# A change to a kernel

A Trainium2 kernel in raw Bass. Each change is traced through the code before it is run; then its result is given, and at the end why.

## The inputs

From the reference program:

~~~python
D_MODEL = 1024
BATCH = 1
SEQ = 128
DEPTH = 2
DEC_BATCH = 1
DEC_SEQ = 512
PAST_LEN = 128
GRID_W = 64
N_MIXERS = 2
N_DA = (DEPTH + 1) // 2
N_ML = DEPTH // 2
DA_HEADS = 8
DA_DK = 64
DA_DV = 2 * DA_DK
DA_QK = DA_HEADS * 2 * DA_DK
DA_V = DA_HEADS * DA_DV
ML_HEADS = 4
ML_DK = D_MODEL // 2 // ML_HEADS
ML_DV = D_MODEL // ML_HEADS
ML_QK = ML_HEADS * ML_DK
ML_V = ML_HEADS * ML_DV
ML_GATES = 2 * 2 * ML_HEADS
ML_IN = 2 * ML_QK + 2 * ML_V + ML_GATES
ML_CHUNK = 64
CONV_W = 3
D_FF = 2816
Q_BLOCK = 128
ROPE_THETA = 10000.0
ALPHA = (2 * DEPTH) ** 0.25
BETA = (8 * DEPTH) ** -0.25
EPS = 1e-5
kernel_name = 'hybrid_diffattn_mlstm_dit_step'
~~~

The reference program's inputs, by name, type and shape:

~~~text
x_prompt: float32 [1, 128, 1024]
x_sample: float32 [1, 512, 1024]
c: float32 [1, 1024]
cache_k: float32 [1, 1, 128, 8, 2, 64]
cache_v: float32 [1, 1, 128, 8, 128]
state_C: float32 [1, 1, 2, 4, 128, 256]
state_n: float32 [1, 1, 2, 4, 128]
state_m: float32 [1, 1, 2, 4]
c_ctx: float32 [1024]
ada_w: float32 [2, 1024, 6144]
ada_b: float32 [2, 6144]
ln_g: float32 [2, 2, 1024]
ln_b: float32 [2, 2, 1024]
da_w_qkv: float32 [1, 1024, 3072]
da_lam: float32 [1, 4, 64]
da_subln: float32 [1, 128]
da_w_o: float32 [1, 1024, 1024]
ml_w_in: float32 [1, 1024, 3088]
ml_conv_w: float32 [1, 3, 1024]
ml_conv_b: float32 [1, 1024]
ml_b_gate: float32 [1, 16]
ml_norm_w: float32 [1, 4, 256]
ml_w_out: float32 [1, 1024, 1024]
ffn_w_up: float32 [2, 1024, 5632]
ffn_conv_w: float32 [2, 3, 5632]
ffn_conv_b: float32 [2, 5632]
ffn_w_down: float32 [2, 2816, 1024]
~~~

## The kernel

This version passes the check below. Parts that the changes do not touch are left out, as marked.

~~~python
import math
from contextlib import ExitStack
import numpy as np
import concourse.bass as bass
from concourse import mybir
F32 = mybir.dt.float32
F32R = mybir.dt.float32r
ALU = mybir.AluOpType
ACT = mybir.ActivationFunctionType
AX = mybir.AxisListType
P = 128
D = 1024
KT = D // P
CTX, LAT = 128, 512
PAST = 128
C0, L0 = 1, CTX + 2
TP = 644
HALF = TP // 2
DFF = 2816
GH = DFF // P // 2
WMAX = GH * P
DA_HEADS, DK = 8, 64
ML_HEADS, MDK, MDV = 4, 128, 256
GRID_W = 64
DEPTH = 2
ALPHA = (2 * DEPTH) ** 0.25
EPS = 1e-5
LAM_INIT = 0.8 - 0.6 * math.exp(-0.3 * 0)
QSCALE = DK ** -0.5
KSCALE = MDK ** -0.5
NMOD = 6 * KT
AS = KT
NA = DEPTH * NMOD // AS
BUILD = 3
V_ADAB = 0
V_LNG = V_ADAB + DEPTH * NMOD
V_LNB = V_LNG + DEPTH * 2 * KT
V_FCW = V_LNB + DEPTH * 2 * KT
V_FCB = V_FCW + DEPTH * 2 * 3 * 2 * GH
V_MCW = V_FCB + DEPTH * 2 * 2 * GH
V_MCB = V_MCW + 3 * KT
V_SUB = V_MCB + KT
V_MNW = V_SUB + 1
V_N0 = V_MNW + KT
V_M0 = V_N0 + 2 * ML_HEADS
V_BG = V_M0 + 2 * ML_HEADS
V_LAM = V_BG + 16
V_COND = V_LAM + 4 * DK
NV = V_COND + 2 * KT
U_QKV = 0
U_WO = U_QKV + 3 * DA_HEADS
U_FFN0 = U_WO + KT
U_MLIN = U_FFN0 + 2 * (2 * GH + KT)
U_MLOUT = U_MLIN + 6 * ML_HEADS
U_FFN1 = U_MLOUT + KT
U_END = U_FFN1 + 2 * (2 * GH + KT)
MCOP = 3 * DA_HEADS + 4 * GH
PIECES = ((0, 0, L0 - 1, 0, 0), (0, L0 - 1, HALF, L0 - 1, 1), (1, 0, HALF, HALF, 1))
SPANS = ((C0, C0 + CTX, 0), (L0, L0 + LAT, 1))
def hybrid_step(nc, a, o):
    ctx = ExitStack()
    with ctx:
        def sb(name, shape, dt=F32, scope=ctx):
            return scope.enter_context(nc.sbuf_tensor(name, shape, dt))
        def ps(name, shape, scope=ctx):
            return scope.enter_context(nc.psum_tensor(name, shape, F32))
        def sem(name):
            return ctx.enter_context(nc.semaphore(name))
        X = sb("X", [P, KT, TP])
        Hh = sb("Hh", [P, KT, TP], F32R)
        Hl = sb("Hl", [P, KT, TP], F32R)
        wraw = [sb(f"wraw{k}", [P, WMAX]) for k in range(2)]
        whi = [sb(f"whi{k}", [P, WMAX], F32R) for k in range(2)]
        wlo = [sb(f"wlo{k}", [P, WMAX], F32R) for k in range(2)]
# ... lines 75 to 77 left out
        mean_w = sb("mean_w", [P, P])
        cond = sb("cond", [P, KT, 2])
        mods = sb("mods", [P, DEPTH * NMOD, 2])
        la = sb("la", [P, KT, 2])
        lb = sb("lb", [P, KT, 2])
        xa = sb("xa", [P, KT])
        xb = sb("xb", [P, KT])
        nst = sb("nst", [P, 2, ML_HEADS])
        mst = sb("mst", [P, 2, ML_HEADS])
        sx = sb("sx", [P, TP + 2])
        ss = sb("ss", [P, TP])
        rs = sb("rs", [P, 2, HALF])
        h32t = sb("h32t", [P, 2, TP])
        h32 = [h32t[:, k, :] for k in range(2)]
        with ExitStack() as s:
            sq = sb("sq", [P, KT, TP], F32, s)
        with ExitStack() as s:
            Gh = sb("Gh", [P, GH, TP], F32R, s)
            Gl = sb("Gl", [P, GH, TP], F32R, s)
            fus = [sb(f"fus{k}", [P, TP + 2], F32, s) for k in range(2)]
            fcv = [sb(f"fcv{k}", [P, TP], F32, s) for k in range(2)]
            fsg = sb("fsg", [P, TP], F32, s)
            fpr = sb("fpr", [P, TP], F32, s)
        with ExitStack() as s:
            awr = [sb(f"awr{k}", [P, 2, 512], F32, s) for k in range(AS)]
            ahi = [sb(f"ahi{k}", [P, 2, 512], F32R, s) for k in range(AS // 2)]
            alo = [sb(f"alo{k}", [P, 2, 512], F32R, s) for k in range(AS // 2)]
# ... lines 105 to 107 left out
        with ExitStack() as s:
# ... lines 109 to 112 left out
            KW = TP - 2 + PAST
# ... lines 114 to 145 left out
            c0 = sb("c0", [P, 2, MDV], F32, s)
# ... lines 147 to 158 left out
            gt = sb("gt", [P, 5, 16], F32, s)
# ... lines 160 to 168 left out
        pj = [ps(f"pj{k}", [P, 2, 512]) for k in range(1)]
        with ExitStack() as s:
            pj.append(ps("pj1", [P, 2, 512], s))
            st_mu = ps("st_mu", [P, 2, 512], s)
            st_va = ps("st_va", [P, 2, 512], s)
# ... lines 174 to 188 left out
        w_hi, w_lo = sem("w_hi"), sem("w_lo")
        tile_done = sem("tile_done")
        pj_copied = sem("pj_copied")
        pj_added = sem("pj_added")
# ... lines 193 to 197 left out
        cond_hi, cond_ready, ones_ready = sem("cond_hi"), sem("cond_ready"), sem("ones_ready")
        h32_ready, h_hi, h_ready = sem("h32_ready"), sem("h_hi"), sem("h_ready")
        o_ready, x_ready = sem("o_ready"), sem("x_ready")
        sx_ready, mu_done, d_ready, sq_ready, ss_ready, va_done, sd_ready = (
            sem(n) for n in ("sx_ready", "mu_done", "d_ready", "sq_ready", "ss_ready", "va_done", "sd_ready"))
        conv_ready, silu_ready, prod_ready, g_hi, g_ready = (
            sem(n) for n in ("conv_ready", "silu_ready", "prod_ready", "g_hi", "g_ready"))
        out_done, y_ready = sem("out_done"), sem("y_ready")
# ... lines 206 to 227 left out
        def loop(eng, n, body):
            with eng.Fori(0, n) as i:
                body(i)
# ... lines 231 to 243 left out
                def body(i):
                    for k in range(AS):
                        sp.wait_ge(aw_lo[k % 2], AS // 2 * i + k // 2 + 1)
                        sp.dma_start(awr[k][:, :, :].rearrange("p a n -> p (a n)"), w[bass.ds(AS * i + AS + k, 1)].rearrange(
                            "a p n -> p (a n)")).then_inc(aw_landed[k], 16)
                loop(sp, NA - 1, body)
            def load_run(w, base, n, width, at=0):
                def body(i):
                    for k in range(2):
                        load(w[bass.ds(2 * i + k + at, 1)].rearrange("a p n -> p (a n)"), base // 2 + i, k, width)
# ... lines 254 to 285 left out
        def _(pool):
            nc.gpsimd.memset(ones[:, :], 1.0)
            nc.gpsimd.memset(mean_w[:, :], 1.0 / D).then_inc(ones_ready, 1)
            def split_run(base, n, width):
                def body(i):
                    for k in range(2):
                        pool.wait_ge(w_hi, base + 2 * i + k + 1)
                        nc.gpsimd.tensor_tensor(wlo[k][:, 0:width], wraw[k][:, 0:width],
                                                whi[k][:, 0:width].bitcast(F32), ALU.subtract).then_inc(w_lo, 1)
                loop(pool, n // 2, body)
            def modulation(i):
                for k in range(0, AS, 2):
                    pool.wait_ge(aw_hi, AS * i + k + 1)
                    nc.gpsimd.tensor_tensor(alo[k % 4][:, :, :], awr[k][:, :, :], ahi[k % 4][:, :, :].bitcast(F32),
                                            ALU.subtract).then_inc(aw_lo[0], 1)
            loop(pool, NA, modulation)
            def split_ffn(base):
                for half in range(2):
                    b = base + half * (2 * GH + KT)
                    split_run(b + 2 * (1 - half), 2 * GH - 2 * (1 - half), D)
                    split_run(b + 2 * GH, KT, WMAX)
            def output_lo(src, h_inst):
                def body(j):
                    pool.wait_ge(h_hi, KT * h_inst + j + 1)
                    lo, x, hi = (t[:, bass.ds(j, 1), :].rearrange("p a t -> p (a t)") for t in (Hl, src, Hh))
                    nc.gpsimd.tensor_tensor(lo, x, hi.bitcast(F32), ALU.subtract).then_inc(o_ready, 1)
                loop(pool, KT, body)
            def residual(n):
                for j in range(KT):
                    pool.wait_ge(h32_ready, KT * (n + 1) + j + 1)
                    nc.gpsimd.tensor_scalar(X[:, j, :], X[:, j, :], xa[:, j:j + 1], xb[:, j:j + 1], ALU.mult,
                                            ALU.add).then_inc(x_ready, 1)
            split_run(U_QKV, 3 * DA_HEADS + 2, D)
            output_lo(O32, 1)
            split_run(U_WO + 2, KT, D)
            residual(0)
            split_ffn(U_FFN0)
            split_run(U_MLIN, 2, D)
            residual(1)
            split_run(U_MLIN + 2, 6 * ML_HEADS, D)
            output_lo(O32m, 4)
            split_run(U_MLOUT + 2, KT, D)
            residual(2)
            split_ffn(U_FFN1)
        @block.tensor
        def _(pe):
            mm = nc.tensor.matmul
            def tile(pair, k, ks, n_k=KT, src=None, pairs=1, read=None):
                v = 2 * pair + k
                hi, lo = src or (Hh, Hl)
                out = pj[k if pairs == 2 else 0]
                if ks[0] == 0:
                    pe.wait_ge(w_lo, v + 1)
                    if read is None and (not isinstance(v, int) or v > 0):
                        read = (pj_copied, v)
                    if read:
                        pe.wait_ge(*read)
                for j in ks:
                    wh, wl = whi[k][:, j * P:(j + 1) * P], wlo[k][:, j * P:(j + 1) * P]
                    for n, (w, x) in enumerate(((wh, hi), (wh, lo), (wl, hi))):
                        for c in range(2):
                            last = mm(out[:, c, 0:HALF], w, x[:, j, c * HALF:(c + 1) * HALF],
                                      start=(j == 0 and n == 0), stop=(j == n_k - 1 and n == 2))
                if ks[-1] == n_k - 1:
                    last.then_inc(tile_done, 1)
            FULL = range(KT)
            def first_pair(pair, n_k, ready, base, src=None, reads=((), ())):
                for j in range(n_k):
                    pe.wait_ge(ready, base + j + 1)
                    for k in range(2):
                        tile(pair, k, [j], n_k, src, pairs=2, read=reads[k])
# ... lines 357 to 368 left out
                def body(i):
                    for c in range(2):
                        n = 2 * i + c
                        if not isinstance(i, int) or i > 0:
                            pe.wait_ge(row_copied, n - 1)
                        for kp in range(KT // 2):
                            k = KT // 2 * c + kp
                            pe.wait_ge(aw_lo[k % 2], AS // 2 * i + k // 2 + 1)
                            for r in range(2):
                                for part, w in enumerate((ahi[k % 4], alo[k % 4])):
                                    last = mm(prow[c][:, :], condr[:, 2 * kp + r, :], w[:, r, :],
                                              start=(kp + r + part == 0), stop=(kp == KT // 2 - 1 and r + part == 2))
                            last.then_inc(aw_used, 1)
                        if not isinstance(i, int) or n > 0:
                            turn_rows(n - 1, 1 - c)
# ... lines 384 to 386 left out
                    body(i)
                turn_rows(2 * NA - 1, 1)
            def layer_norm_stats(n):
                pe.wait_ge(sx_ready, KT * (n + 1))
                if n:
                    pe.wait_ge(sd_ready, n)
                for c in range(2):
                    last = mm(st_mu[:, c, 0:HALF], mean_w[:, :], sx[:, c * HALF:(c + 1) * HALF], start=True, stop=True)
                last.then_inc(mu_done, 1)
                for c in range(2):
                    pe.wait_ge(ss_ready, 2 * n + c + 1)
                    mm(st_va[:, c, 0:HALF], mean_w[:, :], ss[:, c * HALF:(c + 1) * HALF],
                       start=True, stop=True).then_inc(va_done, 1)
            def ffn(layer, base, h_inst):
                for half in range(2):
                    b = base + half * (2 * GH + KT)
                    def up(i):
                        for k in range(2):
                            tile(b // 2 + i, k, FULL, pairs=2, read=(pj_copied, copied + 2 * i + k - 1))
                    copied, added = 3 * DA_HEADS + (2 * layer + half) * 2 * GH + layer * 6 * ML_HEADS, KT * (1 + 2 * layer + half + layer)
                    pe.wait_ge(pj_added, added + 2)
                    if half == 0:
                        first_pair(b // 2, KT, h_ready, KT * h_inst)
                    else:
                        up(0)
                    with pe.Fori(1, GH) as i:
                        up(i)
                    def down(i):
                        for k in range(2):
                            tile((b + 2 * GH) // 2 + i, k, range(GH), GH, (Gh, Gl), pairs=2, read=(pj_added, added + 2 * i + k + 1))
                    pe.wait_ge(pj_copied, copied + 2 * GH)
                    first_pair((b + 2 * GH) // 2, GH, g_ready, GH * (2 * layer + half), (Gh, Gl))
                    with pe.Fori(1, KT // 2) as i:
                        down(i)
            pe.wait_ge(ones_ready, 1)
# ... lines 422 to 486 left out
            def step(m, par, first=False, last=False):
                h = 2 * m + par
                u = 3 + 9 * h
                n = 2 * m + 1 if par == 0 else 2 * m + 2
                vq = 6 * m + 3 * (par + 1)
                pq = [unit(m, 3 * (par + 1) + c) for c in range(3)]
                lo, hi = range(0, 4), range(4, 8)
                pe.wait_ge(qk_ready, 2 * h + 2)
                scores(5 * h, h, par, 4)
                if not last:
                    tile(*pq[0], lo)
                turn(5 * h, u, 4)
                scores(5 * h + 1, h, par, 0)
                if not last:
                    tile(*pq[0], hi)
                turn(5 * h + 1, u + 1, 0)
                scores(5 * h + 2, h, par, 1)
                values_ctx(h, par)
                if not last:
                    tile(*pq[1], lo)
                turn(5 * h + 2, u + 2, 1)
                scores(5 * h + 3, h, par, 2)
                if not last:
                    swap(vq, u + 3, h32[0])
                    tile(*pq[1], hi)
                e = 0 if last else 1
                turn(5 * h + 3, u + 3 + e, 2)
                scores(5 * h + 4, h, par, 3)
                if not last:
                    tile(*pq[2], lo)
                turn(5 * h + 4, u + 4 + e, 3)
                if not last:
                    swap(vq + 1, u + 6, h32[1])
                values_lat(h, par, u + 4 + e)
                if not last:
                    tile(*pq[2], hi)
                rms(h, u + 5 + 2 * e)
                if not last:
                    turn_v(vq + 2, u + 8)
# ... lines 526 to 635 left out
            def m_head(h):
                def unit(c):
                    return ML0 + 3 * h + c // 2, c % 2
                def mt(c, ks=FULL):
                    tile(*unit(c), ks, read=(pj_copied, MCOP + 6 * h + c))
                u = 2 + 13 * h
                lo, hi = range(0, 4), range(4, 8)
                mt(0)
                rows(u, h, 0)
                mt(1)
                rows(u + 1, h, 1)
                mt(2)
                m_scores(h, 0, 4)
                mt(3)
                m_turn(u + 2, h, 0, 4)
                m_scores(h, 1, 0)
                m_turn_v(u + 3, 0, MCOP + 6 * h + 3)
                m_turn_v(u + 4, 1, MCOP + 6 * h + 4)
                mt(4, lo)
                m_turn(u + 5, h, 1, 0)
                m_scores(h, 2, 1)
                mt(4, hi)
                m_turn(u + 6, h, 2, 1)
                m_scores(h, 3, 2)
                m_values(h, 0, u + 4)
                m_turn_k(u + 7)
                m_values(h, 1, u + 6)
                mt(5, lo)
                m_turn(u + 8, h, 3, 2)
                m_scores(h, 4, 3)
                m_states(u + 9, h)
                mt(5, hi)
                m_turn(u + 10, h, 4, 3)
                m_values(h, 2, u + 10)
                m_sum(u + 11, hO, mo_free, 3 * h + 3)
                m_sum(u + 12, sq2, msq_ready, h + 1)
# ... lines 672 to 682 left out
        def _(act):
            fn = nc.scalar.activation
            def split(pair, k, width=D, guard=True):
                act.wait_ge(w_landed[k], 16 * (pair + 1))
                if guard:
                    act.wait_ge(tile_done, 2 * pair + k - 1)
                nc.scalar.copy(whi[k][:, 0:width], wraw[k][:, 0:width]).then_inc(w_hi, 1)
            def evac(pair, k, dst, pairs=1):
                act.wait_ge(tile_done, 2 * pair + k + 1)
                nc.scalar.copy(dst.rearrange("p (a b) -> p a b", a=2), pj[k if pairs == 2 else 0][:, :, 0:HALF]
                               ).then_inc(pj_copied, 1)
            def h_build(inst, n32):
                for j in range(KT):
                    act.wait_ge(h32_ready, KT * n32 + j + 1)
                    nc.scalar.copy(Hh[:, j, :], h32[j % 2][:, :]).then_inc(h_hi, 1)
            def layer_norm(n):
                for c in range(2):
                    act.wait_ge(d_ready, 2 * n + c + 1)
                    fn(sq[:, :, c * HALF:(c + 1) * HALF], X[:, :, c * HALF:(c + 1) * HALF], ACT.Square).then_inc(sq_ready, 1)
                act.wait_ge(va_done, 2 * n + 2)
                fn(rs[:, :, :], st_va[:, :, 0:HALF], ACT.Sqrt, bias=EPS).then_inc(sd_ready, 1)
            def out_tiles(base, width=D, last_width=D):
                def body(i):
                    for k in range(2):
                        split(base // 2 + i + 1, k, width)
                loop(act, KT // 2 - 1, body)
                if last_width:
                    for k in range(2):
                        split(base // 2 + KT // 2, k, last_width)
            def ffn(layer, base, last=False):
                for half in range(2):
                    b = base + half * (2 * GH + KT)
                    cnt = (2 * layer + half) * GH
                    def body(i, width=D):
                        if not isinstance(i, int) or cnt + i > 0:
                            act.wait_ge(conv_ready, 2 * cnt + 2 * i)
                        evac(b // 2 + i, 0, fus[0][:, 1:TP + 1], pairs=2)
                        split(b // 2 + i + 1, 0, width)
                        evac(b // 2 + i, 1, fus[1][:, 1:TP + 1], pairs=2)
                        split(b // 2 + i + 1, 1, width)
                        act.wait_ge(conv_ready, 2 * cnt + 2 * i + 1)
                        fn(fsg[:, :], fcv[0][:, :], ACT.Silu).then_inc(silu_ready, 1)
                        act.wait_ge(prod_ready, cnt + i + 1)
                        g = Gh[:, bass.ds(i, 1), :].rearrange("p a t -> p (a t)") if not isinstance(i, int) else Gh[:, i, :]
                        nc.scalar.copy(g, fpr[:, :]).then_inc(g_hi, 1)
                    body(0)
                    with act.Fori(1, GH - 1) as i:
                        body(i)
                    body(GH - 1, WMAX)
                    b += 2 * GH
                    out_tiles(b, WMAX, 0 if last and half else D)
            act.wait_ge(vec_in, 16)
            fn(cond[:, :, :].rearrange("p a b -> p (a b)"), vec[:, V_COND:V_COND + 2 * KT], ACT.Silu)
            act.drain()
            nc.scalar.copy(condr[:, :, 0:2], cond[:, :, :]).then_inc(cond_hi, 1)
            def modulation(i, build=False):
                for k in range(AS):
                    act.wait_ge(aw_landed[k], 16 * (i + 1))
# ... lines 741 to 802 left out
            def output_hi(src, done, tiles, per=1):
                for j in tiles:
                    act.wait_ge(done, j // per + 1)
                    nc.scalar.copy(Hh[:, j, :], src[:, j, :]).then_inc(h_hi, 1)
# ... lines 807 to 879 left out
            step(DA_HEADS // 2 - 1, 0)
            step(DA_HEADS // 2 - 1, 1, last=True)
            output_hi(O32, onorm, (KT - 1,))
            out_tiles(U_WO)
            layer_norm(0)
            h_build(2, 1)
            ffn(0, U_FFN0, last=False)
            layer_norm(1)
            h_build(3, 2)
            act.wait_ge(wg_in, 16)
            nc.scalar.copy(wgh[:, :, :], wgf[:, :, :]).then_inc(wgh_ready, 1)
            act.wait_ge(ax_ready, 1)
            fn(lft[:, :], lft[:, :], ACT.Exp, scale=-1.0)
            act.drain()
            fn(lft[:, :], lft[:, :], ACT.Ln, bias=1.0).then_inc(ln_ready, 1)
            def m_exps(n, i):
                act.wait_ge(mm_ready, n + 1)
# ... lines 897 to 912 left out
            def m_head(h):
# ... lines 914 to 982 left out
                act.wait_ge(mt_free, u + 12)
                fn(sq2[:, :, :], hO[:, :, :], ACT.Square).then_inc(msq_ready, 1)
                act.wait_ge(mt_full, u + 13)
                fn(rs[:, :, :], mT[:, :, 0:HALF], ACT.Sqrt, scale=1.0 / MDV, bias=EPS).then_inc(mt_free, 1)
            m_head(0)
            with act.Fori(1, ML_HEADS) as h:
                m_head(h)
            split(U_MLOUT // 2, 1)
            output_hi(O32m, mout_done, range(KT), per=2)
            out_tiles(U_MLOUT)
            layer_norm(2)
            h_build(5, 3)
            ffn(1, U_FFN1, last=True)
            layer_norm(3)
        @block.vector
        def _(dve):
            tt, ts, stt = nc.vector.tensor_tensor, nc.vector.tensor_scalar, nc.vector.scalar_tensor_tensor
            def col(i, n=1):
                return vec[:, bass.ds(i, n)] if not isinstance(i, int) else vec[:, i:i + n]
            def add_bias(pm, t0, t1):
                b = vec[:, V_ADAB + t0:V_ADAB + t1]
                tt(mods[:, t0:t1, :], pm[:, t0:t1, :], b[:, :, None].to_broadcast([P, t1 - t0, 2]), ALU.add)
# ... lines 1005 to 1032 left out
            def mod(layer, which):
                at = layer * NMOD + which * KT
                return mods[:, at:at + KT, :]
            def coefficients(ln, shift=None, scale=None):
                at = (2 * ln[0] + ln[1]) * KT
                g, b = vec[:, V_LNG + at:V_LNG + at + KT], vec[:, V_LNB + at:V_LNB + at + KT]
                if shift is None:
                    ts(xa[:, :], g, 1.0, None, ALU.mult)
                    ts(xb[:, :], b, 1.0, None, ALU.mult)
                    dve.drain()
                    return
                ts(xa[:, :], g, ALPHA, None, ALU.mult)
                ts(xb[:, :], b, ALPHA, None, ALU.mult)
                ts(la[:, :, :], scale, 1.0, None, ALU.add)
                dve.drain()
                tt(lb[:, :, :], la[:, :, :], b[:, :, None].to_broadcast([P, KT, 2]), ALU.mult)
                dve.drain()
                tt(lb[:, :, :], lb[:, :, :], shift, ALU.add)
                tt(la[:, :, :], la[:, :, :], g[:, :, None].to_broadcast([P, KT, 2]), ALU.mult)
                dve.drain()
            def clear_pads(t):
                nc.vector.memset(t[:, 0:C0], 0.0)
                nc.vector.memset(t[:, C0 + CTX:L0], 0.0)
                nc.vector.memset(t[:, L0 + LAT:TP], 0.0)
            def h_build(inst):
                for k in range(2):
                    clear_pads(h32[k])
                dve.drain()
                def lo(j):
                    dve.wait_ge(h_hi, KT * inst + j + 1)
                    tt(Hl[:, j, :], h32[j % 2][:, :], Hh[:, j, :].bitcast(F32), ALU.subtract).then_inc(h_ready, 1)
                for j in range(KT):
                    if j >= 2:
                        lo(j - 2)
                    dve.drain()
                    for t0, t1, m in SPANS:
                        last = ts(h32[j % 2][:, t0:t1], X[:, j, t0:t1], la[:, j, m:m + 1], lb[:, j, m:m + 1],
                                  ALU.mult, ALU.add)
                    last.then_inc(h32_ready, 1)
                lo(KT - 2)
                lo(KT - 1)
            def gated(base, gate, pairs_of, acc, n):
                if acc:
                    nc.vector.memset(sx[:, :], 0.0)
                    dve.drain()
                def body(i):
                    for k in range(2):
                        dve.wait_ge(tile_done, base + 2 * i + k + 1)
                        for bank, c0, c1, at, m in PIECES:
                            x = X[:, bass.ds(2 * i + k, 1), at:at + c1 - c0].rearrange("p a t -> p (a t)")
                            gt = mods[:, bass.ds(gate + 2 * i + k, 1), m]
                            last = stt(out=x, in0=pj[k][:, bank, c0:c1], scalar=gt, in1=x, op0=ALU.mult, op1=ALU.add)
                        last.then_inc(pj_added, 1)
                        dve.drain()
                        if acc:
                            tt(sx[:, 0:TP], sx[:, 0:TP], X[:, bass.ds(2 * i + k, 1), :].rearrange("p a t -> p (a t)"),
                               ALU.add).then_inc(sx_ready, 1)
                            dve.drain()
                loop(dve, KT // 2, body)
            def layer_norm(n):
                dve.wait_ge(mu_done, n + 1)
                for c in range(2):
                    x = X[:, :, c * HALF:(c + 1) * HALF]
                    tt(x, x, st_mu[:, c:c + 1, 0:HALF].to_broadcast([P, KT, HALF]), ALU.subtract).then_inc(d_ready, 1)
                for c in range(2):
                    dve.wait_ge(sq_ready, 2 * n + c + 1)
                    nc.vector.tensor_reduce(ss[:, c * HALF:(c + 1) * HALF], sq[:, :, c * HALF:(c + 1) * HALF].rearrange(
                        "p j t -> p t j"), AX.X, ALU.add).then_inc(ss_ready, 1)
                dve.wait_ge(sd_ready, n + 1)
                nc.vector.reciprocal(rs[:, :, :], rs[:, :, :])
                dve.drain()
                for c in range(2):
                    x = X[:, :, c * HALF:(c + 1) * HALF]
                    tt(x, x, rs[:, c:c + 1, :].to_broadcast([P, KT, HALF]), ALU.mult)
                dve.drain()
            def ffn(layer, base):
                for k in range(2):
                    nc.vector.memset(fus[k][:, 0:1], 0.0)
                    nc.vector.memset(fus[k][:, TP + 1:TP + 2], 0.0)
                dve.drain()
                for half in range(2):
                    b = base + half * (2 * GH + KT)
                    cnt = (2 * layer + half) * GH
                    w0 = V_FCW + (2 * layer + half) * 3 * 2 * GH
                    b0 = V_FCB + (2 * layer + half) * 2 * GH
                    copied = 3 * DA_HEADS + layer * 6 * ML_HEADS + 2 * cnt
                    def body(i):
                        for k in range(2):
                            f, c = fus[k], fcv[k]
                            dve.wait_ge(pj_copied, copied + 2 * i + k + 1)
                            tap = [col(w0 + 2 * GH * t + 2 * i + k) for t in range(3)]
                            ts(c[:, :], f[:, 1:TP + 1], tap[1], col(b0 + 2 * i + k), ALU.mult, ALU.add)
                            dve.drain()
                            stt(out=c[:, :], in0=f[:, 0:TP], scalar=tap[0], in1=c[:, :], op0=ALU.mult, op1=ALU.add)
                            dve.drain()
                            stt(out=c[:, :], in0=f[:, 2:TP + 2], scalar=tap[2], in1=c[:, :], op0=ALU.mult,
                                op1=ALU.add).then_inc(conv_ready, 1)
                        dve.drain()
                        dve.wait_ge(silu_ready, cnt + i + 1)
                        tt(fpr[:, :], fsg[:, :], fcv[1][:, :], ALU.mult).then_inc(prod_ready, 1)
                        dve.drain()
                        dve.wait_ge(g_hi, cnt + i + 1)
                        gh, gl = (g[:, bass.ds(i, 1), :].rearrange("p a t -> p (a t)") for g in (Gh, Gl))
                        tt(gl, fpr[:, :], gh.bitcast(F32), ALU.subtract).then_inc(g_ready, 1)
                    loop(dve, GH, body)
                    if half == 0:
                        dve.wait_ge(x_ready, KT * (2 * layer + 1))
                    gated(b + 2 * GH, layer * NMOD + 5 * KT, 2, half == 1, None)
            nc.vector.memset(xa[:, :], 0.0).then_inc(pj_added, 1)
            nc.vector.memset(xb[:, :], 0.0).then_inc(pj_added, 1)
            dve.wait_ge(const_in, 16)
            tt(pick[:, :], ident[:, 0:2], ident[:, 2:4], ALU.add)
# ... lines 1145 to 1219 left out
            def step(m, par, last=False):
                h = 2 * m + par
                u = 3 + 9 * h
                n = h + 1
                e = 0 if last else 1
                for i, k in ((4, 0), (0, 1), (1, 2)):
                    nmax(5 * h + k, i)
                    combine(5 * h + k, i)
                    turned(5 * h + k, i)
                nmax(5 * h + 3, 2)
                if not last:
                    rotate(u + 3, h32[0])
                combine(5 * h + 3, 2)
                if not last:
                    q_lo(n, 1 - par)
                turned(5 * h + 3, 2)
                nmax(5 * h + 4, 3)
                combine(5 * h + 4, 3)
                turned(5 * h + 4, 3)
                if not last:
                    rotate(u + 6, h32[1])
                    k_lo(n, 1 - par)
                dve.wait_ge(t_free, u + 6 + 2 * e)
                nc.vector.reciprocal(rs[:, :, :], rs[:, :, :])
                dve.drain()
                ot = O32[:, bass.ds(h, 1), :].rearrange("p a t -> p (a t)") if not isinstance(h, int) else O32[:, h, :]
                stt(out=ot, in0=ot, scalar=lam[:, 6:7], in1=rs[:, :, :].rearrange("p a b -> p (a b)"), op0=ALU.mult,
                    op1=ALU.mult).then_inc(onorm, 1)
                if not last:
                    values_lo(n, 1 - par)
# ... lines 1250 to 1260 left out
            step(DA_HEADS // 2 - 1, 0)
            step(DA_HEADS // 2 - 1, 1, last=True)
            coefficients((0, 0), mod(0, 3), mod(0, 4))
            gated(U_WO, 2 * KT, 2, True, 0)
            for w in range(2):
                dve.wait_ge(kv_out[w], 16 * DA_HEADS)
            layer_norm(0)
            h_build(2)
            ffn(0, U_FFN0)
            layer_norm(1)
            coefficients((0, 1), mod(1, 0), mod(1, 1))
            h_build(3)
            nc.vector.memset(vc[:, MDV:MDV + 2], 1.0)
            nc.vector.memset(msm[:, 22:24], 0.0)
            nc.vector.memset(mask[:, 0:3 * P], 0.0)
# ... lines 1276 to 1462 left out
                m_head(h)
            dve.wait_ge(x_ready, 2 * KT)
            coefficients((1, 0), mod(1, 3), mod(1, 4))
            gated(U_MLOUT, NMOD + 2 * KT, 2, True, 0)
            layer_norm(2)
            dve.wait_ge(c_out, 32 * ML_HEADS)
            h_build(5)
            ffn(1, U_FFN1)
            coefficients((1, 1))
            layer_norm(3)
            for j in range(KT):
                ts(X[:, j, :], X[:, j, :], xa[:, j:j + 1], xb[:, j:j + 1], ALU.mult, ALU.add).then_inc(y_ready, 1)
def _rope_tables():
    nf = DK // 4
    inv = (np.float32(10000.0) ** (-np.arange(nf, dtype=np.float32) / np.float32(nf))).astype(np.float32)
    tok = np.arange(LAT)
    pos = np.stack([tok // GRID_W, tok % GRID_W]).astype(np.float32)
    t = np.zeros((P, 2, LAT), np.float32)
    for p in range(P):
        d = p % DK
        ang = pos[d // (2 * nf)] * inv[d % nf]
        t[p, 0] = np.cos(ang)
        t[p, 1] = np.sin(ang) * (-1.0 if d % (2 * nf) < nf else 1.0)
    return t
# ... lines 1487 to 1496 left out
def _units(w, tiles, kt):
    return np.ascontiguousarray(w.reshape(kt, P, -1, P).transpose(2, 1, 0, 3)[tiles].reshape(len(tiles), P, kt * P))
# ... lines 1499 to 1535 left out
_OUTS = {"yT": (P, KT, TP), "cache_kT": (DA_HEADS, P, CTX), "cache_vT": (DA_HEADS, P, CTX),
         "state_C": (2 * ML_HEADS, P, MDV), "state_n": (P, 2 * ML_HEADS), "state_m": (2 * ML_HEADS,)}
def kernel(**inputs):
# ... lines 1539 to 1542 left out
    a = {n[3:]: nc.dram_tensor(n, v.shape, F32, kind="ExternalInput").ap() for n, v in arrays.items()}
    o = {n: nc.dram_tensor(f"out_{n}", s, F32, kind="ExternalOutput").ap() for n, s in _OUTS.items()}
# ... lines 1545 to 1553 left out
~~~

## The check

Each version is built for the chip and then run in the instruction-level simulator with its race detector on. The run must end, and the outputs must be finite and agree with the reference within bounds. A version can fail by a data race, a semaphore race, a deadlock, NaN or inf, wrong values, a read of memory that it has not written, or a refusal by the build. The simulator fills memory that was never written with NaN and refuses most reads of bytes that still belong to an earlier tile.

## Change 1, to the kernel above

~~~diff
--- before.py
+++ after.py
@@ -55,6 +55,9 @@
 U_FFN1 = U_MLOUT + KT
 U_END = U_FFN1 + 2 * (2 * GH + KT)
 MCOP = 3 * DA_HEADS + 4 * GH
+RUNS = (0, 2, 3, 5)
+LAST = KT - 1
+ADDS = LAST - 1
 PIECES = ((0, 0, L0 - 1, 0, 0), (0, L0 - 1, HALF, L0 - 1, 1), (1, 0, HALF, HALF, 1))
 SPANS = ((C0, C0 + CTX, 0), (L0, L0 + LAT, 1))
 def hybrid_step(nc, a, o):
@@ -90,14 +93,13 @@
         h32t = sb("h32t", [P, 2, TP])
         h32 = [h32t[:, k, :] for k in range(2)]
         with ExitStack() as s:
-            sq = sb("sq", [P, KT, TP], F32, s)
-        with ExitStack() as s:
             Gh = sb("Gh", [P, GH, TP], F32R, s)
             Gl = sb("Gl", [P, GH, TP], F32R, s)
             fus = [sb(f"fus{k}", [P, TP + 2], F32, s) for k in range(2)]
             fcv = [sb(f"fcv{k}", [P, TP], F32, s) for k in range(2)]
             fsg = sb("fsg", [P, TP], F32, s)
             fpr = sb("fpr", [P, TP], F32, s)
+            sqj = [sb(f"sqj{k}", [P, TP], F32, s) for k in range(2)]
         with ExitStack() as s:
             awr = [sb(f"awr{k}", [P, 2, 512], F32, s) for k in range(AS)]
             ahi = [sb(f"ahi{k}", [P, 2, 512], F32R, s) for k in range(AS // 2)]
@@ -198,8 +200,9 @@
         cond_hi, cond_ready, ones_ready = sem("cond_hi"), sem("cond_ready"), sem("ones_ready")
         h32_ready, h_hi, h_ready = sem("h32_ready"), sem("h_hi"), sem("h_ready")
         o_ready, x_ready = sem("o_ready"), sem("x_ready")
-        sx_ready, mu_done, d_ready, sq_ready, ss_ready, va_done, sd_ready = (
-            sem(n) for n in ("sx_ready", "mu_done", "d_ready", "sq_ready", "ss_ready", "va_done", "sd_ready"))
+        sx_ready, mu_done, musq_ready, sq_ready, ss_ready, va_done, var_ready, rstd_ready, rstd_psum, xn_ready = (
+            sem(n) for n in ("sx_ready", "mu_done", "musq_ready", "sq_ready", "ss_ready", "va_done", "var_ready", "rstd_ready",
+                             "rstd_psum", "xn_ready"))
         conv_ready, silu_ready, prod_ready, g_hi, g_ready = (
             sem(n) for n in ("conv_ready", "silu_ready", "prod_ready", "g_hi", "g_ready"))
         out_done, y_ready = sem("out_done"), sem("y_ready")
@@ -299,34 +302,62 @@
                     nc.gpsimd.tensor_tensor(alo[k % 4][:, :, :], awr[k][:, :, :], ahi[k % 4][:, :, :].bitcast(F32),
                                             ALU.subtract).then_inc(aw_lo[0], 1)
             loop(pool, NA, modulation)
-            def split_ffn(base):
-                for half in range(2):
-                    b = base + half * (2 * GH + KT)
-                    split_run(b + 2 * (1 - half), 2 * GH - 2 * (1 - half), D)
-                    split_run(b + 2 * GH, KT, WMAX)
+            def split_ffn(base, n, first):
+                b = base + 2 * GH + KT
+                split_run(base + first, 2 * GH - first, D)
+                split_run(base + 2 * GH, KT, WMAX)
+                split_run(b, 2 * GH, D)
+                out_split(b + 2 * GH, n, WMAX, 0)
             def output_lo(src, h_inst):
                 def body(j):
                     pool.wait_ge(h_hi, KT * h_inst + j + 1)
                     lo, x, hi = (t[:, bass.ds(j, 1), :].rearrange("p a t -> p (a t)") for t in (Hl, src, Hh))
                     nc.gpsimd.tensor_tensor(lo, x, hi.bitcast(F32), ALU.subtract).then_inc(o_ready, 1)
                 loop(pool, KT, body)
-            def residual(n):
+            def out_split(base, n, width, first):
+                for i in range(first, KT):
+                    k = i % 2
+                    pool.wait_ge(w_hi, base + i + 1)
+                    nc.gpsimd.tensor_tensor(wlo[k][:, 0:width], wraw[k][:, 0:width],
+                                            whi[k][:, 0:width].bitcast(F32), ALU.subtract).then_inc(w_lo, 1)
+                    if i >= 3:
+                        add_square(n, i - 2)
+                for j in range(KT - 2, LAST):
+                    add_square(n, j)
+            def add_square(n, j):
+                pool.wait_ge(sq_ready, KT * n + j + 1)
+                if j == 1:
+                    if n:
+                        pool.wait_ge(va_done, n)
+                    nc.gpsimd.tensor_tensor(ss[:, :], sqj[0][:, :], sqj[1][:, :], ALU.add).then_inc(ss_ready, 1)
+                else:
+                    pool.wait_ge(ss_ready, ADDS * n + j - 1)
+                    nc.gpsimd.tensor_tensor(ss[:, :], ss[:, :], sqj[j % 2][:, :], ALU.add).then_inc(ss_ready, 1)
+            def h_lo(inst):
                 for j in range(KT):
-                    pool.wait_ge(h32_ready, KT * (n + 1) + j + 1)
+                    pool.wait_ge(h_hi, KT * inst + j + 1)
+                    nc.gpsimd.tensor_tensor(Hl[:, j, :], h32[j % 2][:, :], Hh[:, j, :].bitcast(F32), ALU.subtract).then_inc(h_ready, 1)
+            def residual():
+                for j in range(KT):
                     nc.gpsimd.tensor_scalar(X[:, j, :], X[:, j, :], xa[:, j:j + 1], xb[:, j:j + 1], ALU.mult,
                                             ALU.add).then_inc(x_ready, 1)
             split_run(U_QKV, 3 * DA_HEADS + 2, D)
             output_lo(O32, 1)
-            split_run(U_WO + 2, KT, D)
-            residual(0)
-            split_ffn(U_FFN0)
+            out_split(U_WO, 0, D, 2)
+            split_run(U_FFN0, 2, D)
+            h_lo(2)
+            residual()
+            split_ffn(U_FFN0, 1, 2)
             split_run(U_MLIN, 2, D)
-            residual(1)
+            h_lo(3)
+            residual()
             split_run(U_MLIN + 2, 6 * ML_HEADS, D)
             output_lo(O32m, 4)
-            split_run(U_MLOUT + 2, KT, D)
-            residual(2)
-            split_ffn(U_FFN1)
+            out_split(U_MLOUT, 2, D, 2)
+            split_run(U_FFN1, 2, D)
+            h_lo(5)
+            residual()
+            split_ffn(U_FFN1, 3, 2)
         @block.tensor
         def _(pe):
             mm = nc.tensor.matmul
@@ -387,16 +418,22 @@
                     body(i)
                 turn_rows(2 * NA - 1, 1)
             def layer_norm_stats(n):
-                pe.wait_ge(sx_ready, KT * (n + 1))
+                pe.wait_ge(sx_ready, LAST * (n + 1))
                 if n:
-                    pe.wait_ge(sd_ready, n)
+                    pe.wait_ge(rstd_psum, n)
                 for c in range(2):
-                    last = mm(st_mu[:, c, 0:HALF], mean_w[:, :], sx[:, c * HALF:(c + 1) * HALF], start=True, stop=True)
+                    mm(st_mu[:, c, 0:HALF], mean_w[:, :], sx[:, c * HALF:(c + 1) * HALF], start=True, stop=False)
+                pe.wait_ge(ss_ready, ADDS * (n + 1))
+                for c in range(2):
+                    mm(st_va[:, c, 0:HALF], mean_w[:, :], ss[:, c * HALF:(c + 1) * HALF], start=True, stop=False)
+                pe.wait_ge(pj_added, 2 + KT * (RUNS[n] + 1))
+                for c in range(2):
+                    last = mm(st_mu[:, c, 0:HALF], mean_w[:, :], X[:, LAST, c * HALF:(c + 1) * HALF], start=False, stop=True)
                 last.then_inc(mu_done, 1)
+                pe.wait_ge(sq_ready, KT * (n + 1))
                 for c in range(2):
-                    pe.wait_ge(ss_ready, 2 * n + c + 1)
-                    mm(st_va[:, c, 0:HALF], mean_w[:, :], ss[:, c * HALF:(c + 1) * HALF],
-                       start=True, stop=True).then_inc(va_done, 1)
+                    last = mm(st_va[:, c, 0:HALF], mean_w[:, :], sqj[LAST % 2][:, c * HALF:(c + 1) * HALF], start=False, stop=True)
+                last.then_inc(va_done, 1)
             def ffn(layer, base, h_inst):
                 for half in range(2):
                     b = base + half * (2 * GH + KT)
@@ -414,8 +451,12 @@
                     def down(i):
                         for k in range(2):
                             tile((b + 2 * GH) // 2 + i, k, range(GH), GH, (Gh, Gl), pairs=2, read=(pj_added, added + 2 * i + k + 1))
-                    pe.wait_ge(pj_copied, copied + 2 * GH)
-                    first_pair((b + 2 * GH) // 2, GH, g_ready, GH * (2 * layer + half), (Gh, Gl))
+                    d = (b + 2 * GH) // 2
+                    for js in (range(GH - 1), (GH - 1,)):
+                        for k in range(2):
+                            for j in js:
+                                pe.wait_ge(g_ready, GH * (2 * layer + half) + j + 1)
+                                tile(d, k, [j], GH, (Gh, Gl), pairs=2, read=(pj_copied, copied + 2 * GH - 1 + k))
                     with pe.Fori(1, KT // 2) as i:
                         down(i)
             pe.wait_ge(ones_ready, 1)
@@ -691,16 +732,38 @@
                 act.wait_ge(tile_done, 2 * pair + k + 1)
                 nc.scalar.copy(dst.rearrange("p (a b) -> p a b", a=2), pj[k if pairs == 2 else 0][:, :, 0:HALF]
                                ).then_inc(pj_copied, 1)
-            def h_build(inst, n32):
+            def h_build(inst, n):
                 for j in range(KT):
-                    act.wait_ge(h32_ready, KT * n32 + j + 1)
-                    nc.scalar.copy(Hh[:, j, :], h32[j % 2][:, :]).then_inc(h_hi, 1)
+                    act.wait_ge(xn_ready, KT * n + j + 1)
+                    if j >= 2:
+                        act.wait_ge(h_ready, KT * (n + 1) + j - 1)
+                    for t0, t1, m in SPANS:
+                        fn(h32[j % 2][:, t0:t1], X[:, j, t0:t1], ACT.Identity, scale=la[:, j, m:m + 1], bias=lb[:, j, m:m + 1])
+                    for t0, t1, m in SPANS:
+                        last = fn(Hh[:, j, t0:t1], X[:, j, t0:t1], ACT.Identity, scale=la[:, j, m:m + 1], bias=lb[:, j, m:m + 1])
+                    last.then_inc(h_hi, 1)
+            def square(n, j):
+                act.wait_ge(pj_added, 2 + KT * RUNS[n] + j + 1)
+                if j >= 2:
+                    act.wait_ge(ss_ready, ADDS * n + max(1, j - 2))
+                fn(sqj[j % 2][:, :], X[:, j, :], ACT.Square).then_inc(sq_ready, 1)
             def layer_norm(n):
-                for c in range(2):
-                    act.wait_ge(d_ready, 2 * n + c + 1)
-                    fn(sq[:, :, c * HALF:(c + 1) * HALF], X[:, :, c * HALF:(c + 1) * HALF], ACT.Square).then_inc(sq_ready, 1)
-                act.wait_ge(va_done, 2 * n + 2)
-                fn(rs[:, :, :], st_va[:, :, 0:HALF], ACT.Sqrt, bias=EPS).then_inc(sd_ready, 1)
+                nc.scalar.preload_act_table_set("natural_log_exp_and_others")
+                act.wait_ge(mu_done, n + 1)
+                fn(rs[:, :, :], st_mu[:, :, 0:HALF], ACT.Square).then_inc(musq_ready, 1)
+                act.wait_ge(var_ready, n + 1)
+                fn(rs[:, :, :].rearrange("p a b -> p (a b)"), sx[:, 0:TP], ACT.Ln)
+                act.drain()
+                fn(rs[:, :, :], rs[:, :, :], ACT.Exp, scale=-0.5).then_inc(rstd_ready, 1)
+                act.drain()
+                nc.scalar.copy(st_va[:, :, 0:HALF], rs[:, :, :]).then_inc(rstd_psum, 1)
+            def acc_tiles(base, n, width, last_width):
+                for j in range(KT):
+                    if j < KT - 2:
+                        split(base // 2 + j // 2 + 1, j % 2, width)
+                    elif last_width:
+                        split(base // 2 + KT // 2, j % 2, last_width)
+                    square(n, j)
             def out_tiles(base, width=D, last_width=D):
                 def body(i):
                     for k in range(2):
@@ -730,7 +793,10 @@
                         body(i)
                     body(GH - 1, WMAX)
                     b += 2 * GH
-                    out_tiles(b, WMAX, 0 if last and half else D)
+                    if half:
+                        acc_tiles(b, 2 * layer + 1, WMAX, 0 if last else D)
+                    else:
+                        out_tiles(b, WMAX)
             act.wait_ge(vec_in, 16)
             fn(cond[:, :, :].rearrange("p a b -> p (a b)"), vec[:, V_COND:V_COND + 2 * KT], ACT.Silu)
             act.drain()
@@ -880,12 +946,12 @@
             step(DA_HEADS // 2 - 1, 0)
             step(DA_HEADS // 2 - 1, 1, last=True)
             output_hi(O32, onorm, (KT - 1,))
-            out_tiles(U_WO)
+            acc_tiles(U_WO, 0, D, D)
             layer_norm(0)
-            h_build(2, 1)
+            h_build(2, 0)
             ffn(0, U_FFN0, last=False)
             layer_norm(1)
-            h_build(3, 2)
+            h_build(3, 1)
             act.wait_ge(wg_in, 16)
             nc.scalar.copy(wgh[:, :, :], wgf[:, :, :]).then_inc(wgh_ready, 1)
             act.wait_ge(ax_ready, 1)
@@ -989,11 +1055,14 @@
                 m_head(h)
             split(U_MLOUT // 2, 1)
             output_hi(O32m, mout_done, range(KT), per=2)
-            out_tiles(U_MLOUT)
+            acc_tiles(U_MLOUT, 2, D, D)
             layer_norm(2)
-            h_build(5, 3)
+            h_build(5, 2)
             ffn(1, U_FFN1, last=True)
             layer_norm(3)
+            for j in range(KT):
+                act.wait_ge(xn_ready, KT * 3 + j + 1)
+                fn(X[:, j, :], X[:, j, :], ACT.Identity, scale=xa[:, j:j + 1], bias=xb[:, j:j + 1]).then_inc(y_ready, 1)
         @block.vector
         def _(dve):
             tt, ts, stt = nc.vector.tensor_tensor, nc.vector.tensor_scalar, nc.vector.scalar_tensor_tensor
@@ -1054,57 +1123,47 @@
                 nc.vector.memset(t[:, 0:C0], 0.0)
                 nc.vector.memset(t[:, C0 + CTX:L0], 0.0)
                 nc.vector.memset(t[:, L0 + LAT:TP], 0.0)
-            def h_build(inst):
-                for k in range(2):
-                    clear_pads(h32[k])
-                dve.drain()
-                def lo(j):
-                    dve.wait_ge(h_hi, KT * inst + j + 1)
-                    tt(Hl[:, j, :], h32[j % 2][:, :], Hh[:, j, :].bitcast(F32), ALU.subtract).then_inc(h_ready, 1)
-                for j in range(KT):
-                    if j >= 2:
-                        lo(j - 2)
-                    dve.drain()
-                    for t0, t1, m in SPANS:
-                        last = ts(h32[j % 2][:, t0:t1], X[:, j, t0:t1], la[:, j, m:m + 1], lb[:, j, m:m + 1],
-                                  ALU.mult, ALU.add)
-                    last.then_inc(h32_ready, 1)
-                lo(KT - 2)
-                lo(KT - 1)
-            def gated(base, gate, pairs_of, acc, n):
+            def gated(base, gate, acc):
                 if acc:
                     nc.vector.memset(sx[:, :], 0.0)
+                    for k in range(2):
+                        clear_pads(h32[k])
                     dve.drain()
-                def body(i):
-                    for k in range(2):
-                        dve.wait_ge(tile_done, base + 2 * i + k + 1)
-                        for bank, c0, c1, at, m in PIECES:
-                            x = X[:, bass.ds(2 * i + k, 1), at:at + c1 - c0].rearrange("p a t -> p (a t)")
-                            gt = mods[:, bass.ds(gate + 2 * i + k, 1), m]
-                            last = stt(out=x, in0=pj[k][:, bank, c0:c1], scalar=gt, in1=x, op0=ALU.mult, op1=ALU.add)
-                        last.then_inc(pj_added, 1)
+                def tile(j, k):
+                    dve.wait_ge(tile_done, base + j + 1)
+                    for bank, c0, c1, at, m in PIECES:
+                        x = X[:, bass.ds(j, 1), at:at + c1 - c0].rearrange("p a t -> p (a t)")
+                        gt = mods[:, bass.ds(gate + j, 1), m]
+                        last = stt(out=x, in0=pj[k][:, bank, c0:c1], scalar=gt, in1=x, op0=ALU.mult, op1=ALU.add)
+                    last.then_inc(pj_added, 1)
+                if not acc:
+                    def body(i):
+                        for k in range(2):
+                            tile(2 * i + k, k)
                         dve.drain()
-                        if acc:
-                            tt(sx[:, 0:TP], sx[:, 0:TP], X[:, bass.ds(2 * i + k, 1), :].rearrange("p a t -> p (a t)"),
-                               ALU.add).then_inc(sx_ready, 1)
-                            dve.drain()
-                loop(dve, KT // 2, body)
+                    loop(dve, KT // 2, body)
+                    return
+                for j in range(KT):
+                    tile(j, j % 2)
+                    if j < LAST:
+                        dve.drain()
+                        tt(sx[:, 0:TP], sx[:, 0:TP], X[:, j, :], ALU.add).then_inc(sx_ready, 1)
+                        dve.drain()
             def layer_norm(n):
-                dve.wait_ge(mu_done, n + 1)
-                for c in range(2):
-                    x = X[:, :, c * HALF:(c + 1) * HALF]
-                    tt(x, x, st_mu[:, c:c + 1, 0:HALF].to_broadcast([P, KT, HALF]), ALU.subtract).then_inc(d_ready, 1)
-                for c in range(2):
-                    dve.wait_ge(sq_ready, 2 * n + c + 1)
-                    nc.vector.tensor_reduce(ss[:, c * HALF:(c + 1) * HALF], sq[:, :, c * HALF:(c + 1) * HALF].rearrange(
-                        "p j t -> p t j"), AX.X, ALU.add).then_inc(ss_ready, 1)
-                dve.wait_ge(sd_ready, n + 1)
-                nc.vector.reciprocal(rs[:, :, :], rs[:, :, :])
-                dve.drain()
-                for c in range(2):
-                    x = X[:, :, c * HALF:(c + 1) * HALF]
-                    tt(x, x, rs[:, c:c + 1, :].to_broadcast([P, KT, HALF]), ALU.mult)
-                dve.drain()
+                dve.wait_ge(va_done, n + 1)
+                dve.wait_ge(musq_ready, n + 1)
+                sx2 = sx[:, 0:TP].rearrange("p (a b) -> p a b", a=2)
+                stt(out=sx2, in0=rs[:, :, :], scalar=-1.0, in1=st_va[:, :, 0:HALF], op0=ALU.mult, op1=ALU.add)
+                dve.drain()
+                ts(sx[:, 0:TP], sx[:, 0:TP], 0.0, EPS, ALU.max, ALU.add).then_inc(var_ready, 1)
+                dve.wait_ge(rstd_ready, n + 1)
+                tt(st_mu[:, :, 0:HALF], st_mu[:, :, 0:HALF], rs[:, :, :], ALU.mult)
+                dve.wait_ge(rstd_psum, n + 1)
+                for j in range(KT):
+                    x = X[:, j, :].rearrange("p (a b) -> p a b", a=2)
+                    tt(x, x, st_va[:, :, 0:HALF], ALU.mult)
+                    dve.drain()
+                    tt(x, x, st_mu[:, :, 0:HALF], ALU.subtract).then_inc(xn_ready, 1)
             def ffn(layer, base):
                 for k in range(2):
                     nc.vector.memset(fus[k][:, 0:1], 0.0)
@@ -1137,7 +1196,12 @@
                     loop(dve, GH, body)
                     if half == 0:
                         dve.wait_ge(x_ready, KT * (2 * layer + 1))
-                    gated(b + 2 * GH, layer * NMOD + 5 * KT, 2, half == 1, None)
+                    if half:
+                        if layer == 0:
+                            coefficients((0, 1), mod(1, 0), mod(1, 1))
+                        else:
+                            coefficients((1, 1))
+                    gated(b + 2 * GH, layer * NMOD + 5 * KT, half == 1)
             nc.vector.memset(xa[:, :], 0.0).then_inc(pj_added, 1)
             nc.vector.memset(xb[:, :], 0.0).then_inc(pj_added, 1)
             dve.wait_ge(const_in, 16)
@@ -1261,15 +1325,12 @@
             step(DA_HEADS // 2 - 1, 0)
             step(DA_HEADS // 2 - 1, 1, last=True)
             coefficients((0, 0), mod(0, 3), mod(0, 4))
-            gated(U_WO, 2 * KT, 2, True, 0)
+            gated(U_WO, 2 * KT, True)
             for w in range(2):
                 dve.wait_ge(kv_out[w], 16 * DA_HEADS)
             layer_norm(0)
-            h_build(2)
             ffn(0, U_FFN0)
             layer_norm(1)
-            coefficients((0, 1), mod(1, 0), mod(1, 1))
-            h_build(3)
             nc.vector.memset(vc[:, MDV:MDV + 2], 1.0)
             nc.vector.memset(msm[:, 22:24], 0.0)
             nc.vector.memset(mask[:, 0:3 * P], 0.0)
@@ -1463,15 +1524,11 @@
                 m_head(h)
             dve.wait_ge(x_ready, 2 * KT)
             coefficients((1, 0), mod(1, 3), mod(1, 4))
-            gated(U_MLOUT, NMOD + 2 * KT, 2, True, 0)
+            gated(U_MLOUT, NMOD + 2 * KT, True)
             layer_norm(2)
             dve.wait_ge(c_out, 32 * ML_HEADS)
-            h_build(5)
             ffn(1, U_FFN1)
-            coefficients((1, 1))
             layer_norm(3)
-            for j in range(KT):
-                ts(X[:, j, :], X[:, j, :], xa[:, j:j + 1], xb[:, j:j + 1], ALU.mult, ALU.add).then_inc(y_ready, 1)
 def _rope_tables():
     nf = DK // 4
     inv = (np.float32(10000.0) ** (-np.arange(nf, dtype=np.float32) / np.float32(nf))).astype(np.float32)
~~~

### Trace

1. Hunks in diff order.
- Constants: `RUNS`, `LAST`=7, `ADDS`=6.
- Buffers: `sq` removed; `sqj[0..1]` appended to the FFN scope.
- Semaphores: `d_ready`, `sd_ready` out; `musq_ready`, `var_ready`, `rstd_ready`, `rstd_psum`, `xn_ready` in.
- Pool: `out_split`, `add_square`, `h_lo`; `residual` loses its wait.
- PE: statistics accumulate in two parts in `st_mu`/`st_va`; the first down pair is reordered.
- ACT: `h_build`, `square`, `layer_norm`, `acc_tiles`, final `y`.
- DVE: `h_build` removed; `gated` and `layer_norm` rewritten; coefficients moved earlier.

2. Counts for `square`. `pj_added` starts with 2 from the memsets, then grows by 8 per run: WO, FFN0 halves, MLOUT, FFN1 halves are runs 0 to 5. The accumulating ones are 0, 2, 3, 5, which equals `RUNS`. The wait `2 + KT*RUNS[n] + j + 1` is met by tile j's add. For j=0 of n=1 that is 19, the first add of run 2.

3. `sqj` reuse. At j=2, slot 0 needs add 1 finished: `ss_ready >= 6n+1`. At j=3, slot 1 was also read by add 1: `max(1,1)`. At j=4, add 2 gives count 2. At j=7, add 5 gives count 5. For the next norm, slot 1 was read by PE before `va_done`; ACT passed `var_ready`, which follows it. Slot 0 was read by add 6, which PE waited for through `ss_ready 6(n+1)`. Closed.

4. Pool order, with base U_WO. ACT at j splits unit base+2+j, then squares j. Pool at i=3 waits `w_hi` base+4 (split at j=1), releases tile base+3, then add 1 waits `sq_ready` 2, which needs tile 1 only. At i=7 it needs split j=5, which needs tile base+5 done, whose low part was issued at i=5. Adds 1..5 run in the loop and 6 after it, so 6 = `ADDS`. ACT at j=7 needs add 5, issued at i=7 after square 5. No cycle. In FFN `first` is 0: the two extra units come from `body(GH - 1, WMAX)`. FFN1 ends with `last_width` 0, and Pool takes no further unit. Counts of `w_lo` stay 8 per output run.

5. Does `ss` get overwritten under PE? Add 1 of n waits `va_done >= n`, one per norm, now incremented once. Later adds wait the previous `ss_ready`. Closed.

6. PE statistics. `sx_ready` counts j=0..6: 7(n+1). `st_mu` and `st_va` are [P,2,512] fp32, so each c has its own bank and `start=True` cannot clear another open group. X[:,7] is added after `pj_added` 2+8(RUNS+1), and the `sqj[1]` square after `sq_ready` 8(n+1). At n=0 that is 10 and 8. Reuse at n+1: DVE's last PSUM reads precede its next `sx_ready` increments, and ACT's copy precedes `rstd_psum`.

7. Norm chain. ACT squares the mean into `rs`; DVE forms `st_va - rs` with one PSUM input, drains, clamps, and signals. ACT takes Ln, drains, Exp, drains, and copies to `st_va`. Meanwhile DVE multiplies `st_mu` by `rs`: other banks than `st_va`, one PSUM input, fp32 output, all legal. DVE's read of `st_mu` at j=0 lies behind the drain between the two tt. X·rstd − mu·rstd is the norm. Ln and Exp share a set, and their error, per the Trainium skill's page "ScalarE: Activation LUTs", is hundreds of ULP at most, which is small here.

8. Down pair. k=0 waits `copied + 2*GH - 1`, the evac of up tile 2GH-2 out of `pj[0]`; k=1 waits one more for `pj[1]`. `g_ready` 10 needs only body(9). j=10 accumulates later in each slot's own banks. Closed.

9. `h_build`. `h_ready` stands at 8 after instance 0; tile j-2 of n makes 8(n+1)+j-1, the value waited for. Pads of `h32` are cleared by DVE at the start of `gated`, before `pj_added`. Are the pads of `Hh` a fault, since ACT writes only SPANS? `Hl` there becomes 0 − Hh, so the hi and lo products with `wh` cancel; at most `wl*hi` remains. The old contents came from a whole-row copy of O32 or O32m, whose pad values are set in omitted lines.

10. X hazards. `residual` follows all eight `h_hi`, so ACT and DVE are finished with X; DVE waits `x_ready` 8 or 24 before the half-0 adds. `coefficients` in half 1 rewrites `xa`, `la` after that wait. The final `y` on ACT reads `xa` set before `gated`. Closed.

11. Does PE start on aliased PSUM while DVE still reads `st_mu` for later j? In the FFN only pj0/pj1 are used, which are distinct from it. For mLSTM, `wgh_ready` follows ACT's whole `h_build(3)`, hence `xn_ready` 16. PE's other mLSTM waits are partly left out.

12. Scope aliasing. Gh+Gl are 56672 B, fus 5168, fcv 5152, fsg+fpr 5152, so `sqj` occupies scope offsets of about 72,200 to 77,400, beyond the old FFN end and beyond old `sq` (20608). `square(0,j)` now runs before DVE's `kv_out` wait, and `square(2,j)` before `c_out`. ACT's evac into `fus` for layer 1 was gated by the DVE `h_build(5)` after `c_out`; now `xn_ready`, `h_hi` and Pool's `h_ready` bypass it. If the DMA sources share those bytes, this is a race. Offsets of `c0` and the cache staging lie in omitted declarations, so the printed lines show no overlap. Early loads into scope bytes above about 72,200 are equally unseen.

13. Removed waits. `h32_ready` is no longer raised after instance 0; its printed later consumers in Pool and ACT were all replaced. `sd_ready` and `d_ready` have no printed user left.

14. Weighing. All counted protocols close, and so do the arithmetic and engine rules. The riskiest accesses are the `sqj` and `fus` writes ahead of `kv_out` and `c_out`; a data race there is the main possible failure, then a pad error. For the new accesses inside shared buffers, the closing line is `act.wait_ge(ss_ready, ADDS * n + max(1, j - 2))`. The forecast is a pass, with the unseen aliasing as residual risk.

Verdict before the run: it passes the check (chance of passing: 63 in 100).

### Result

The version failed with a data race.

~~~text
RaceCondition: Single-core race (core 0)
WRITE(fus1) without proper synchronization with prior op READ(c0) that updates c_out to 112, but this WRITE only waited on c_out >= 96. The prior op is SDMA packets on HWDGE queue of Activation (qActDynamicHW) engines 0,1,2,3,4,5,6,7,8,9,10,11,12,13,14,15 (#42 on engine 0).
Prior Instruction I-8537 : ACT DMACopy out=[dt.float32@out_state_C_set:R[Activation_tmp_8535][[256, 128], [1, 256]], R64[Activation_bcreg1_lo:Activation_bcreg1_hi]] in=[dt.float32@c0_set:[[512, 128], [1, 256]], R64[Activation_bcreg1_lo:Activation_bcreg1_hi]] queue=qActDynamicHW mode=Copy oob_is_err=True cce_op=AluOpType.bypass single_packet=False ant_dge_precooked=True  update:S[c_out]+=16
Current Instruction I-8694 : ACT TensorCopy wait:S[tile_done]>=126 out=[dt.float32@fus1_set+1:[[646, 128], [1, 644]]] in=[dt.float32@pj1_set:[[1024, 128], [512, 2], [1, 322]]]  update:S[pj_copied]++1
~~~

## Trying a fix

Step 12 found it: ACT's evac into `fus1` (I-8694) meets the `c0` store that raises `c_out` to 112, with only 96 of 128 waited for. DVE's wait must precede `layer_norm(2)`, so that `xn_ready` carries 128 to ACT, as `kv_out` already does before `layer_norm(0)`.

~~~diff
--- before.py
+++ after.py
@@ -1526,6 +1526,6 @@
             coefficients((1, 0), mod(1, 3), mod(1, 4))
             gated(U_MLOUT, NMOD + 2 * KT, True)
+            dve.wait_ge(c_out, 32 * ML_HEADS)
             layer_norm(2)
-            dve.wait_ge(c_out, 32 * ML_HEADS)
             ffn(1, U_FFN1)
             layer_norm(3)
~~~

Every `xn_ready` of norm 2 now follows `c_out` 128, and ACT passes them in `h_build(5)` before writing `fus`. Any `c0` range overlapping `fus1` ends below `sqj`, so the earlier squares stay clear of these stores. The stores likely all belong to `m_head`, so waiting earlier should not deadlock. No count or buffer size changes. What remains is a fault in FFN1, norm 3 or the output values that the race hid. Chance of passing: 82 in 100.

The patched version passed the check.

The run confirms that moving DVE's wait for 128 ahead of `layer_norm(2)` closes the reported race, and the check found no second fault; the patched version was not run on a chip. It cures the fault with one moved line and keeps the whole change. It gives up DVE's norm work beside the last state stores. The word "must" in the try is too strong: a wait for 128 on ACT just before `ffn(1, U_FFN1, last=True)` would also put the evac behind the stores. That was not run. The forecast's placing of all stores in `m_head` was a guess at left-out lines.

## Why change 1 failed

The rule is from the Trainium skill's DMA page: only the full completion count shows that a DMA has finished, and issue from the same engine's queue does not. Before the change, DVE's old `h_build(5)` stood behind the wait for that count, and its `h32_ready` gated ACT. The guard `conv_ready` was no help, since layer 0's 2 × 22 convolutions had already met it.

The missing order is real on a chip too. Actual damage needs the DMA to stay unfinished through MLOUT and the norm, so it is unlikely in practice; not run.

The trace in hindsight. Step 12 traced the bypass correctly, down to `fus` and `c_out`, then left it as a residual risk because offsets are omitted. The printed `c0 = sb("c0", [P, 2, MDV], F32, s)` in a sibling scope, and `dve.wait_ge(c_out, 32 * ML_HEADS)` placed directly before the removed `h_build(5)`, showed a protection that the change stripped from ACT. That was reason enough to forecast a failure.

Step 14 then named `act.wait_ge(ss_ready, ADDS * n + max(1, j - 2))` as the closing line. That line orders the reuse of `sqj`; it orders nothing against a state DMA. Its statement that all counted protocols close is false as well, because ACT's write into `fus1` no longer followed the full count of `c_out`.

Step 12's `kv_out` worry is different for `fus`: that DVE wait still precedes `layer_norm(0)` and so `xn_ready`. The squares into `sqj` run ahead of both DVE waits. The patched version leaves that so, and its run reported nothing.

Step 7 credits the ScalarE page with an error bound for Ln as well as Exp; the figures in the hundreds of ULP there are for exp.

To carry over. When work moves to another engine, list each DMA-completion wait that stood before the old work, and check that the first write into shared scope bytes on the new path still follows the full count. A wait left on the old engine protects only what depends on it.
